# A change to a kernel

A Trainium2 kernel in raw Bass. Each change is traced through the code before it is run; then its result is given, and at the end why.

## The inputs

From the reference program:

~~~python
D_MODEL = 1024
BATCH = 1
SEQ = 1024
DEPTH = 2
DEC_BATCH = 8
DEC_SEQ = 8
PAST_LEN = 4096
PAGE_SIZE = 128
N_A = DEPTH // 2
N_B = DEPTH - N_A
CONV_W = 31
E_A = 2 * D_MODEL
HEAD_DIM = 64
N_HEADS = D_MODEL // HEAD_DIM
E_B = N_HEADS * HEAD_DIM
PLE_DIM = 256
Q_BLOCK = 128
F_BIAS_INIT = 3.0
EPS = 1e-6
kernel_name = 'yoco_conformer_fox_decode_step'
_drawn_inputs = setup_inputs
def setup_inputs(seed: int = 0) -> dict:
    key = jax.random.key(seed)
    ks = jax.random.split(key, 32)
    n_pages = PAST_LEN // PAGE_SIZE
    n_used = DEC_BATCH * n_pages
    n_pool = n_used + max(1, n_used // 4)
    f32 = jnp.float32
    def nrm(k, shape, scale):
        return jax.random.normal(k, shape, f32) * scale
    perm = jax.random.permutation(ks[0], n_pool)
    page_table = perm[:n_used].reshape(DEC_BATCH, n_pages).astype(jnp.int32)
    return {
        'x_prompt': nrm(ks[1], (BATCH, SEQ, D_MODEL), 1.0),
        'x_sample': nrm(ks[2], (DEC_BATCH, DEC_SEQ, D_MODEL), 1.0),
        'state_conv': nrm(ks[3], (N_A, DEC_BATCH, CONV_W - 1, E_A), 1.0),
        'cache_k': nrm(ks[4], (n_pool, PAGE_SIZE, N_HEADS, HEAD_DIM), 1.0),
        'cache_v': nrm(ks[5], (n_pool, PAGE_SIZE, N_HEADS, HEAD_DIM), 1.0),
        'cache_logf': jax.nn.log_sigmoid(F_BIAS_INIT + nrm(ks[6], (n_pool, PAGE_SIZE, N_HEADS), 1.0)),
        'page_table': page_table,
        'p_prompt': nrm(ks[7], (DEPTH, BATCH, SEQ, PLE_DIM), 1.0),
        'p_sample': nrm(ks[8], (DEPTH, DEC_BATCH, DEC_SEQ, PLE_DIM), 1.0),
        'a_norm': 1.0 + nrm(ks[9], (N_A, D_MODEL), 0.02),
        'a_w_in': nrm(ks[10], (N_A, D_MODEL, 3 * E_A), D_MODEL ** -0.5),
        'a_conv_w': nrm(ks[11], (N_A, CONV_W, E_A), CONV_W ** -0.5),
        'a_conv_b': nrm(ks[12], (N_A, E_A), 0.02),
        'a_ln_g': 1.0 + nrm(ks[13], (N_A, E_A), 0.02),
        'a_ln_b': nrm(ks[14], (N_A, E_A), 0.02),
        'a_w_out': nrm(ks[15], (N_A, E_A, D_MODEL), E_A ** -0.5),
        'kv_norm': 1.0 + nrm(ks[16], (D_MODEL,), 0.02),
        'kv_w': nrm(ks[17], (D_MODEL, 2 * E_B + N_HEADS), D_MODEL ** -0.5),
        'kv_k_norm': 1.0 + nrm(ks[18], (HEAD_DIM,), 0.02),
        'kv_f_bias': F_BIAS_INIT + nrm(ks[19], (N_HEADS,), 0.1),
        'b_norm': 1.0 + nrm(ks[20], (N_B, D_MODEL), 0.02),
        'b_w_q': nrm(ks[21], (N_B, D_MODEL, 2 * E_B), D_MODEL ** -0.5),
        'b_q_norm': 1.0 + nrm(ks[22], (N_B, HEAD_DIM), 0.02),
        'b_w_out': nrm(ks[23], (N_B, E_B, D_MODEL), E_B ** -0.5),
        'ple_w': nrm(ks[24], (DEPTH, PLE_DIM, D_MODEL), PLE_DIM ** -0.5),
        'ple_gate_w': nrm(ks[25], (DEPTH, D_MODEL, D_MODEL), D_MODEL ** -0.5),
    }
def setup_inputs(seed=0):
    import zlib
    import numpy as np
    out = dict(_drawn_inputs(seed))
    spreads = {}
    factors = {'cache_logf': 3.185,
     'a_conv_b': 4.768,
     'a_ln_g': 7.443,
     'a_ln_b': 8.0,
     'kv_norm': 2.84,
     'kv_k_norm': 2.833,
     'b_norm': 8.0,
     'b_q_norm': 8.0}
    for name, (base, spread) in spreads.items():
        noise = np.random.default_rng([zlib.crc32(name.encode()), seed]).standard_normal(out[name].shape)
        drawn = base * np.exp(spread * noise) if base else spread * noise
        out[name] = __import__('jax').numpy.asarray(drawn.astype(out[name].dtype))
    for name, factor in factors.items():
        out[name] = (out[name] * factor).astype(out[name].dtype)
    return out
~~~

## The kernel

This version passes the check below. Parts that the changes do not touch are left out, as marked.

~~~python
from contextlib import ExitStack
import concourse.bass as bass
from concourse import mybir
F32 = mybir.dt.float32
F32R = mybir.dt.float32r
BF16 = mybir.dt.bfloat16
I32 = mybir.dt.int32
ALU = mybir.AluOpType
ACT = mybir.ActivationFunctionType
AX_X = mybir.AxisListType.X
ds = bass.ds
P = 128
D = 1024
KD = D // P
SEQ = 1024
DB, DS = 8, 8
RS = DB * DS
R = SEQ + RS
RCH = [(0, 384), (384, 768), (768, R)]
EA = 2 * D
NCH = EA // P
CW = 31
HIST = CW - 1
H, HD = 16, 64
# ... lines 25 to 27 left out
PAST, PAGE = 4096, 128
NPG = PAST // PAGE
# ... lines 30 to 32 left out
USAMP = HIST + SEQ
SW = HIST + DS
UEXT = USAMP + DB * SW
NT = 9
NV = CW - NT
SLOT = 10 * P
U_CONV, U_OUT, U_PLE, U_F, U_K, U_Q, U_V, U_Z, U_W, U_TAIL = 0, 48, 64, 72, 73, 81, 89, 97, 105, 113
F_STEPS = 22
FCW = H * R // P
C_AN, C_KN, C_BN, C_LG, C_LB, C_K2, C_Q2, C_FB, C_EPS, C_EPQ, C_N = 0, 8, 16, 24, 40, 56, 57, 58, 59, 60, 61
B_ID, B_MD, B_SD, B_SP, B_MN, B_BF, B_M4, B_N = 0, 128, 256, 384, 640, 1152, 1152, 1408
TILE = 4352
def atleast(eng, sem, value):
    if not isinstance(value, int) or value > 0:
        eng.wait_ge(sem, value)
def flat(ap):
    return ap.rearrange("p a n -> p (a n)")
def build(nc, xT, pT, wA, wO, wP, wB, wW, cw, est, cst, fcon, bcon, ck, cv, clf, ptab,
          yT, cpT, csT, kT, vR, lfT):
    zT = nc.dram_tensor("zT_scr", (NCH, P, R), F32, kind="Internal").ap()
# ... lines 53 to 60 left out
    with ExitStack() as ctx:
        sbuf_base = (nc.sbuf_base + 31) // 32 * 32
        sbuf_end = nc.sbuf_usable_end
        class Map:
            def __init__(self, at):
                self.at = at
            def __call__(self, name, shape, dt=F32):
                n = 2 if dt == BF16 else 4
                for s in shape[1:]:
                    n *= s
                t = nc.alloc_sbuf_tensor_at(name, shape, dt, offset=self.at)
                self.at += (n + 31) // 32 * 32
                assert self.at <= sbuf_end, (name, self.at, sbuf_end)
                return t
        def sem(name):
            return ctx.enter_context(nc.semaphore(name))
        PS = ctx.enter_context(nc.psum_tensor("PS", [P, 8, 512], F32))
        CHAIN = PS[:, 5:8, :].rearrange("p a n -> p (a n)")[:, 0:R]
        m = Map(sbuf_base)
        CST = m("CST", [P, C_N])
        FCON = m("FCON", [P, 3, P])
        IDENT, ONES, BONES = FCON[:, 0, :], FCON[:, 1, :], FCON[:, 2, :]
# ... lines 83 to 94 stand in the diff
        at_c = m.at
        CC = m("CC", [P, NCH, R])
        at_r = m.at
        RAW = [m(f"RAW{s}", [P, SLOT]) for s in range(2)]
        WH = [m(f"WH{s}", [P, SLOT], F32R) for s in range(2)]
        WL = [m(f"WL{s}", [P, SLOT], F32R) for s in range(2)]
        XIN = Map(at_c)("XIN", [P, KD, R])
        m = Map(at_x)
# ... lines 103 to 114 stand in the diff
            a, c = Map(at_split), Map(at_rest)
            return (x, a(f"XH_{l}", [P, KD, R], F32R), a(f"XL_{l}", [P, KD, R], F32R), c(f"PR_{l}", [P, 2, R]),
                    c(f"PH_{l}", [P, 2, R], F32R), c(f"PL_{l}", [P, 2, R], F32R), c(f"SG_{l}", [P, R]),
                    c(f"T2_{l}", [P, R]))
        X2 = Map(at_x)("X2", [P, KD, R])
        X3 = Map(at_x)("X3", [P, KD, R])
        PLE_T = (ple_tiles(0, X2, at_h, at_c + TILE), ple_tiles(1, X3, at_c, at_h + KD * R * 4))
        RSTD2 = Map(at_c)("RSTD2", [P, R])
        m = Map(at_c + 9 * TILE)
# ... lines 124 to 129 left out
        GH = m("GH", [P, KD, R], F32R)
# ... lines 131 to 138 left out
        SC = Map(m.at)("SC", [P, PAST + P])
# ... lines 140 to 144 left out
        PTD = [m(f"PTD{s}", [P, GP, P]) for s in range(2)]
        VNW = m("VNW", [RS, D])
        BCON = m("BCON", [P, B_BF], BF16)
        QDA = m("QDA", [P, DB, PAIRS, 32])
# ... lines 149 to 161 left out
        PTN = m("PTN", [RS, P])
# ... lines 163 to 167 left out
        QI = [m(f"QI{s}", [P, 2, P], F32R) for s in range(4)]
# ... lines 169 to 175 left out
        KX = [Map(at_r)("KX0", [P, 2, SEQ], F32R), KX1]
        m = Map(at_r + 2 * SLOT * 4)
        KV += [m(f"KV{6 + s}", [P, GP // 2, D]) for s in range(2)]
        VP = [m("VP0", [P, NQ, P]), VP1]
        OPA = Map(at_h)("OPA", [P, PAIRS, R])
        OL = Map(at_h)("OL", [P, PAIRS, R], F32R)
        OH = Map(at_h + 4 * KD * R)("OH", [P, PAIRS, R], F32R)
        m = Map(at_r + 6 * SLOT * 4)
        KNW = m("KNW", [P, PAIRS, RS])
        OE = m("OE", [P, 2 * HD])
        s_con, s_pt = sem("con_in"), sem("ptab_in")
        s_xin = [sem(f"xin{k}") for k in range(KD)]
        s_raw = [sem(f"raw_in{s}") for s in range(2)]
        s_rawp = [sem(f"raw_by_pool{s}") for s in range(2)]
        s_hi, s_lo, s_unit = sem("whi"), sem("wlo"), sem("unit_done")
        s_sq0, s_st0, s_sd0, s_inv = sem("sq0"), sem("stat0"), sem("sd0"), sem("rstd_inverted")
# ... lines 192 to 202 stand in the diff
        s_xh, s_xl, s_prin, s_ph, s_pl = (sem(x) for x in ("x_hi", "x_lo", "p_in", "p_hi", "p_lo"))
        s_gate, s_sgp, s_t2, s_x2, s_sq2, s_ss2, s_st2, s_sd2 = (
            sem(x) for x in ("gate_mm", "gate_sig", "ple_prod", "x2", "sq2", "sumsq2", "stat2", "sd2"))
        s_gh, s_gl, s_gain = sem("x2_hi"), sem("x2_lo"), sem("weights_gained")
        s_zx, s_fx = sem("z_scaled"), sem("fl_scaled")
# ... lines 208 to 233 left out
        def paired(eng, n, body):
            for i in (0, 1):
                body(i, i, 0)
            with eng.Fori(1, n // 2 - 1) as i:
                body(2 * i, 0, i)
                body(2 * i + 1, 1, i)
            for i in (n - 2, n - 1):
                body(i, i % 2, i // 2)
        def at(t, i):
            return t[i] if isinstance(i, int) else t[ds(i, 1)].rearrange("x a b -> (x a) b")
        def tile(t, i):
            return t[:, i, :] if isinstance(i, int) else flat(t[:, ds(i, 1), :])
        def decode_rows(t):
            return t[:, SEQ:R].rearrange("p (b t) -> p b t", t=DS)
        def decode_window(ux, j):
            return ux[:, USAMP:UEXT].rearrange("p (b w) -> p b w", w=SW)[:, :, j:j + DS]
        def u_place(ux, r):
            a, b = RCH[r]
            if b <= SEQ:
                return [(ux[:, HIST + a:HIST + b], 0, b - a, False)]
            return [(ux[:, HIST + a:HIST + SEQ], 0, SEQ - a, False),
                    (decode_window(ux, HIST), SEQ - a, R - a, True)]
        def bank(st, r):
# ... lines 257 to 266 stand in the diff
        def unit_bank(st, r):
            return PS[:, UNIT_BANKS[st][r], :]
        def wb(u):
            if u == U_F:
# ... lines 271 to 315 left out
        def evacs(x, c=None):
# ... lines 317 to 319 left out
            before = sum(1 + (order[y // 2] >= 4) for y in range(t))
            return 24 * b + before + 1 + ((order[t // 2] >= 4) if c is None else c)
        @block.sync
        def _(sp):
            def raw(u, src, s, n=KD * P):
                atleast(sp, s_lo, u - 1)
                sp.dma_start(RAW[s][:, 0:n], src).then_inc(s_raw[s], 16)
            for k in range(KD):
                sp.dma_start(XIN[:, k, :], xT[:, k, :]).then_inc(s_xin[k], 16)
                if k == 0:
# ... lines 330 to 368 stand in the diff
            sp.dma_start(X2[:], xT).then_inc(s_x1in, 16)
            for u in range(U_OUT + 4, U_PLE):
                raw(u, wO[u - U_OUT], u % 2)
                late = u - U_OUT - 4
                if late < DB:
                    past_logf(late, 12, 4)
                else:
                    for b in (2 * (late - DB), 2 * (late - DB) + 1):
                        past_logf(b, NPG // 2 + 12, 4)
            for m in range(KD):
                u = U_PLE + m
                raw(u, wP[0, m], u % 2, SLOT)
                if m == 2:
                    sp.wait_ge(s_lfg, 16 * NPG * DB)
                    sp.wait_ge(s_unit, U_PLE - U_OUT)
# ... lines 384 to 387 left out
            def pages(h):
                g, s = h // 2, ring(h)
                b, t = g // 16, g % 16
                for kk in range(2):
                    j = NPG * b + GP * (t % NG) + 2 * (h % 2) + kk
                    page = sp.value_load(PTAB[0:1, j:j + 1], min_val=0, max_val=ck.shape[0] - 1)
                    if kk == 0:
# ... lines 395 to 398 left out
                        elif h == H_UNITS + 6:
                            sp.wait_ge(s_unit, U_W - U_OUT)
# ... lines 401 to 404 left out
                    sp.dma_start(KV[s][:, kk, :], at(ck if t < NG else cv, page)).then_inc(s_kv[s], 16)
# ... lines 406 to 467 left out
        def group(pe, st, s, xh, xl, nk, ready=None, first=True, last=True, off=0, base=0):
            for k in range(nk):
                if ready is not None:
                    pe.wait_ge(ready, base + k + 1 if first else nk + k + 1)
                kk = slice((off + k) * P, (off + k + 1) * P)
                for r, (a, b) in enumerate(RCH):
# ... lines 474 to 476 left out
                    mm = pe.matmul(out, WL[s][:, kk], xh[:, k, a:b], start=False, stop=last and k == nk - 1)
            return mm
        def colsum(pe, st, src, first=True, last=True, w=None):
            for r, (a, b) in enumerate(RCH):
                mm = pe.matmul(bank(st, r)[:, 0:b - a], ONES if w is None else w, src[:, a:b], start=first, stop=last)
            return mm
        @block.tensor
        def _(pe):
            pe.wait_ge(s_con, 32)
# ... lines 486 to 527 stand in the diff
                          ready=ready, first=half == 0, last=half == 1).then_inc(s_unit, 1)
            out0(0, 0, s_ml)
            out0(1, 1)
            with pe.Fori(1, 4) as i:
                out0(2 * i, 0)
                out0(2 * i + 1, 1)
            def ple(l, u0, free_gate, free_p):
                _, xh, xl, _, ph, pl = PLE_T[l][0:6]
                def unit(m, s, i):
                    first = isinstance(m, int) and m == 0
                    pe.wait_ge(s_lo, u0 + m + 1)
                    pe.wait_ge(*(free_gate if first else (s_sgp, KD * l + m)))
                    group(pe, 0, (u0 + s) % 2, xh, xl, KD, ready=s_xl if first else None,
                          base=KD * l).then_inc(s_gate, 1)
                    pe.wait_ge(*(free_p if first else (s_t2, KD * l + m)))
# ... lines 543 to 546 left out
            def main(u, st):
                w = u % 2
                pe.wait_ge(s_lo, u + 1)
                for k in range(KD):
                    if u == U_F:
                        pe.wait_ge(s_gl, k + 1)
                    if u == U_F and k == KD // 2:
                        pe.wait_ge(s_ss2, KD + 1)
                        pe.wait_ge(s_sgp, KD)
                        colsum(pe, 0, SS2).then_inc(s_st2, 1)
                    kk = slice(k * P, (k + 1) * P)
                    for r, (a, b) in enumerate(RCH):
# ... lines 559 to 561 left out
                        mm = pe.matmul(out, WL[w][:, kk], GH[:, k, a:b], start=False, stop=k == KD - 1)
                    if k == KD - 1:
                        mm.then_inc(s_unit, 1)
# ... lines 565 to 598 left out
            def decode_scores(b, t, x):
# ... lines 600 to 612 left out
                for p in (0, 2, 4, 6, 1, 3, 5, 7):
                    j = p // 2
                    mm = pe.matmul(PS[32 * j:32 * j + 32, 4, 256 * x:256 * x + 256], QDA[:, b, p, :],
                                   KV[ring(h)][:, :, P * p:P * p + P], start=False, stop=x == 1 and p % 2 == 1)
                mm.then_inc(s_dd, 1)
            def new_scores(b, ev):
# ... lines 619 to 625 left out
                for x in range(2):
                    for j in range(4):
                        p = 2 * j + x
                        mm = pe.matmul(PS[32 * j:32 * j + 32, 6, 0:RS], QDA[:, b, p, :], KNW[:, p, :],
# ... lines 630 to 644 left out
            def decode_transpose(b, j, ev):
# ... lines 646 to 648 left out
                for kk in range(GP):
                    mm = pe.transpose(PS[:, 6, P * kk:P * kk + P], SC[:, 512 * j + P * kk:512 * j + P * kk + P], IDENT)
# ... lines 651 to 688 left out
            def scores(b, i):
# ... lines 690 to 705 left out
                for wq, wk in ((0, 0), (0, 1), (1, 0)):
                    for c, a, e in chunks:
                        for hl in range(2):
                            rows = slice(HD * hl, HD * hl + HD)
                            mm = pe.matmul(PS[:, 2 * hl + c, 0:e - a], QI[q % 4][rows, wq, :], KX[par][rows, wk, a:e],
                                           start=False, stop=wq == 1)
                mm.then_inc(s_s, 2)
            def prompt_transpose(x):
                nb, hl = order[x % 16 // 2] + 1, x % 2
                pe.wait_ge(s_pn, x + 1)
                for c in range((nb + 3) // 4):
# ... lines 717 to 720 left out
                    for k in range(4 * c, min(nb, 4 * c + 4)):
                        mm = pe.transpose(PS[:, t_bank(x, c), P * (k % 4):P * (k % 4) + P],
                                          PP[hl][:, P * k:P * k + P], IDENT)
                    mm.then_inc(s_trp, 1)
            def prompt_pv(b, i):
# ... lines 726 to 729 left out
                for k in range(order[i] + 1):
                    for hl in range(2):
                        mm = pe.matmul(PS[HD * hl:HD * hl + HD, 7, 0:P], VP[b % 2][:, k, HD * hl:HD * hl + HD],
# ... lines 733 to 756 left out
            for m in range(KD):
                u = U_W + m
                pe.wait_ge(s_lo, u + 1)
# ... lines 760 to 763 left out
        def _(act):
            def hi(u, half_u, s, n=KD * P, conv=False, gained=False):
                if gained:
                    act.wait_ge(s_gain, u - U_F + 1)
                else:
                    act.wait_ge(s_raw[s], 16 * half_u + 16)
                if conv:
                    atleast(act, s_slot, conv_units(u - 2))
                else:
                    act.wait_ge(s_unit, u - 1 - U_OUT)
                act.activation(WH[s][:, 0:n], RAW[s][:, 0:n], ACT.Copy).then_inc(s_hi, 1)
            act.wait_ge(s_con, 32)
            for k in range(KD):
                act.wait_ge(s_xin[k], 16)
                atleast(act, s_st0, k - 1)
                act.activation(T0[k % 2][:], XIN[:, k, :], ACT.Square).then_inc(s_sq0, 1)
# ... lines 780 to 782 left out
            for r, (a, b) in enumerate(RCH):
                i = act.activation(RSTD0[:, a:b], bank(1, r)[:, 0:b - a], ACT.Sqrt, scale=1.0 / D,
                                   bias=CST[:, C_EPS:C_EPS + 1])
            i.then_inc(s_sd0, 1)
            for k in range(KD):
                act.wait_ge(s_t0, k + 1)
                act.activation(HH[:, k, :], T0[k % 2][:], ACT.Copy).then_inc(s_hh, 1)
            def sigmoid_b(n, s, fills, r):
                if r == 0:
# ... lines 792 to 798 stand in the diff
                if r == 0:
# ... lines 800 to 812 stand in the diff
                atleast(act, s_add, n * (NT - 1) + {0: -1, 1: 0, 2: 1}.get(q, q - 2))
                j = NV + q
                o = PROD[(s * NT + q) % 2]
                act.activation(o[:, 0:SEQ], UX[s][:, j:j + SEQ], ACT.Copy, scale=CWT[s][:, j:j + 1])
                act.activation(decode_rows(o), decode_window(UX[s], j), ACT.Copy,
                               scale=CWT[s][:, j:j + 1]).then_inc(s_prod, 1)
            act.wait_ge(s_pad, 2)
            for r in range(3):
                sigmoid_b(0, 0, 1, r)
# ... lines 822 to 870 stand in the diff
                    atleast(act, s_ml, n - 2)
                    act.activation(Y1[n % 3][:], T1[n % 2][:], ACT.Silu, bias=CST[:, C_LB + n:C_LB + n + 1],
                                   scale=CST[:, C_LG + n:C_LG + n + 1]).then_inc(s_y1, 1)
                if n > 0:
                    act.wait_ge(s_m, n)
                    act.activation(MH[:, n - 1, :], Y1[(n - 1) % 3][:], ACT.Copy).then_inc(s_mh, 1)
            with act.Fori(0, 7) as i:
                hi(2 * i + 50, i + 25, 0)
                hi(2 * i + 51, i + 25, 1)
            def hi_next(u0, s, i, n=KD * P, gained=True, less=0):
                hi(u0 + 2 * i + s + 1, i + (u0 + s + 1) // 2 - less, (u0 + s + 1) % 2, n, gained=gained)
            def square2(m):
                act.wait_ge(s_x2, m + 1)
                act.wait_ge(s_ss2, m + 1)
                act.activation(SQ2[:], tile(X2, m), ACT.Square).then_inc(s_sq2, 1)
            def p_hi(l):
                act.wait_ge(s_prin, 16 * (l + 1))
                for j in range(2):
                    act.activation(PLE_T[l][4][:, j, :], PLE_T[l][3][:, j, :], ACT.Copy).then_inc(s_ph, 1)
# ... lines 890 to 903 left out
            act.wait_ge(s_unit, U_PLE - U_OUT)
            act.dma_start(PLE_T[0][3][:], pT[0]).then_inc(s_prin, 16)
            for k in range(KD):
                act.wait_ge(s_x1, k + 1)
                act.activation(PLE_T[0][1][:, k, :], X2[:, k, :], ACT.Copy).then_inc(s_xh, 1)
# ... lines 909 to 926 left out
            for r, (a, b) in enumerate(RCH):
                g = act.activation(RSTD2[:, a:b], bank(0, r)[:, 0:b - a], ACT.Sqrt, scale=1.0 / D,
                                   bias=CST[:, C_EPS:C_EPS + 1])
            g.then_inc(s_sd2, 1)
            def norm(p):
                act.wait_ge(s_n, p + 1)
                atleast(act, s_kn, p)
                scale, eps = (1.0 / HD, C_EPS) if p < PAIRS else (1.0, C_EPQ)
                for r, (a, b) in enumerate(RCH):
                    g = act.activation(RS3[:, a:b], bank(0, r)[:, 0:b - a], ACT.Sqrt, scale=scale,
                                       bias=CST[:, eps:eps + 1])
# ... lines 938 to 1056 left out
            for k in range(PAIRS):
# ... lines 1058 to 1065 left out
                act.activation(OH[:, k, :], OPA[:, k, :], ACT.Copy).then_inc(s_oh, 1)
            for m in range(KD):
# ... lines 1068 to 1072 left out
                act.activation(PLE_T[1][1][:, m, :], X3[:, m, :], ACT.Copy).then_inc(s_xh, 1)
            act.wait_ge(s_unit, U_TAIL - U_OUT)
# ... lines 1075 to 1078 left out
        def _(pool):
            def lo(u, s, n=KD * P):
                pool.wait_ge(s_hi, u + 1)
                pool.tensor_tensor(WL[s][:, 0:n], RAW[s][:, 0:n], WH[s][:, 0:n].bitcast(F32),
                                   ALU.subtract).then_inc(s_lo, 1)
            lo(0, 0)
            lo(1, 1)
# ... lines 1086 to 1092 stand in the diff
                prompt, decode = UX[s][:, HIST:HIST + SEQ], decode_window(UX[s], HIST)
                pool.tensor_tensor(prompt, AS[:, 0:SEQ], prompt, ALU.mult)
                pool.tensor_tensor(decode, decode_rows(AS), decode, ALU.mult).then_inc(s_u, 1)
            def adds(n, s, qs):
                for q in qs:
                    pool.wait_ge(s_prod, n * NT + q + 1)
                    if q == 1:
                        atleast(pool, s_c, n)
                        pool.tensor_tensor(ACC[:], PROD[(s * NT) % 2][:], PROD[(s * NT + 1) % 2][:],
                                           ALU.add).then_inc(s_add, 1)
# ... lines 1103 to 1131 stand in the diff
                                   ALU.subtract).then_inc(s_ml, 1)
            with pool.Fori(0, 7) as i:
                lo(2 * i + 50, 0)
                lo(2 * i + 51, 1)
            def gains(u):
# ... lines 1137 to 1148 left out
            def add2(m):
                pool.wait_ge(s_sq2, m + 1)
                pool.wait_ge(s_ss2, m + 1)
                pool.tensor_tensor(SS2[:], SS2[:], SQ2[:], ALU.add).then_inc(s_ss2, 1)
# ... lines 1153 to 1266 left out
            def split_keys(b):
                pool.wait_ge(s_q[b % 2], 64 * (b // 2 + 1))
                hi, lo = KX[b % 2][:, 0, :], KX[b % 2][:, 1, :]
# ... lines 1270 to 1276 left out
            def split_queries(q):
                pool.wait_ge(s_qi[q % 4], 16 * (q // 4 + 1))
                hi, lo = QI[q % 4][:, 0, :], QI[q % 4][:, 1, :]
# ... lines 1280 to 1303 left out
            for x in range(N_SLOTS):
                b, t = x // 16, x % 16
                last = b == PAIRS - 1
# ... lines 1307 to 1338 left out
        def _(dve):
            dve.wait_ge(s_sd0, 1)
            dve.reciprocal(RSTD0[:], RSTD0[:]).then_inc(s_inv, 1)
            dve.wait_ge(s_inv, 1)
            for k in range(KD + 1):
# ... lines 1344 to 1347 left out
                if k > 0:
                    dve.wait_ge(s_hh, k)
                    dve.tensor_tensor(HL[:, k - 1, :], T0[(k - 1) % 2][:], HH[:, k - 1, :].bitcast(F32),
                                      ALU.subtract).then_inc(s_h, 1)
            def chunk(n, s, i):
                dve.wait_ge(s_u, n + 1)
                atleast(dve, s_c, n)
                w = CWT[s]
                for j in range(NV):
                    for part, (o, x) in enumerate(((CHAIN[:, 0:SEQ], UX[s][:, j:j + SEQ]),
                                                   (decode_rows(CHAIN), decode_window(UX[s], j)))):
                        if j == 0:
                            i = dve.tensor_scalar(o, x, w[:, 0:1], w[:, CW:CW + 1], ALU.mult, ALU.add)
                        else:
                            dve.wait_ge(s_tap, 2 * NV * n + 2 * (j - 1) + part + 1)
                            i = dve.scalar_tensor_tensor(out=o, in0=x, scalar=w[:, j:j + 1], in1=o,
                                                         op0=ALU.mult, op1=ALU.add)
                        i.then_inc(s_tap, 1)
                dve.wait_ge(s_tap, 2 * NV * (n + 1))
                dve.wait_ge(s_add, (n + 1) * (NT - 1))
# ... lines 1368 to 1373 stand in the diff
                dve.scalar_tensor_tensor(out=CC[:, n, :], in0=CHAIN, scalar=-1.0 / EA, in1=CC[:, n, :], op0=ALU.mult,
# ... lines 1375 to 1382 stand in the diff
                    dve.wait_ge(s_xc, n + 1)
                    dve.tensor_tensor(T1[n % 2][:], CHAIN, CC[:, n, :], ALU.mult).then_inc(s_t1, 1)
                if n > 0:
                    dve.wait_ge(s_y1, n)
                    dve.wait_ge(s_z1[(n - 1) % 2], 16 * ((n - 1) // 2 + 1))
                    dve.tensor_tensor(Y1[(n - 1) % 3][:], Y1[(n - 1) % 3][:], Z1[(n - 1) % 2][:],
                                      ALU.mult).then_inc(s_m, 1)
            dve.wait_ge(s_x1in, 16)
            def out0(m, st):
                dve.wait_ge(s_unit, U_OUT + 2 * m + 2 - U_OUT)
# ... lines 1393 to 1399 left out
            def ple(l, u0):
                sg, t2 = PLE_T[l][6:8]
                def unit(m, s, i):
                    dve.wait_ge(s_sgp, KD * l + m + 1)
                    atleast(dve, s_x2, KD * l + m)
                    dve.wait_ge(s_unit, u0 + m + 1 - U_OUT)
# ... lines 1406 to 1410 left out
                    dve.tensor_tensor(x, x, t2[:], ALU.add).then_inc(s_x2, 1)
# ... lines 1412 to 1422 left out
            def past_scan(q):
# ... lines 1424 to 1429 left out
                dve.tensor_tensor_scan(x, x, x, LFP[:, a - 1:a] if q else ZERO[:], ALU.add, ALU.bypass).then_inc(s_cum, 1)
# ... lines 1431 to 1447 left out
                                  ALU.subtract).then_inc(s_xl, 1)
            ple(0, U_PLE)
            for k in range(KD):
                dve.wait_ge(s_gh, k + 1)
# ... lines 1452 to 1458 stand in the diff
                    i = dve.tensor_tensor(out[0:p, a:b], unit_bank(st, r)[0:p, 0:b - a], RSTD2[0:p, a:b], ALU.mult)
                i.then_inc(done, 1)
            def norm(p):
                gain = C_K2 if p < PAIRS else C_Q2
                dve.wait_ge(s_rs, p + 1)
                dve.reciprocal(RS3[:], RS3[:]).then_inc(s_rc, 1)
# ... lines 1465 to 1469 left out
            def rows_first(m):
# ... lines 1471 to 1477 left out
                dve.tensor_copy(VNW[:, P * m:P * m + P], PS[0:RS, 2, 0:P]).then_inc(s_vr, 1)
# ... lines 1479 to 1483 left out
            def forget_series():
                dve.wait_ge(s_fe, 1)
                dve.tensor_scalar(S, E, 1.0, 2.0, ALU.mult, ALU.add).then_inc(s_f, 1)
                dve.wait_ge(s_f, 2)
                dve.reciprocal(S, S).then_inc(s_f, 1)
# ... lines 1489 to 1493 left out
                dve.tensor_scalar(A, S, 1.0 / 15, 0.0, ALU.mult, ALU.add).then_inc(s_f, 1)
# ... lines 1495 to 1564 left out
            def decode_heads(b):
                dve.wait_ge(s_to, b + 1)
                for x in range(2):
                    src = PS[HD * x:HD * x + HD, 6, 0:P].rearrange("p (j x q) -> p j x q", x=2, q=DS)[:, :, x, :]
# ... lines 1569 to 1686 left out
    conv = units(a_w_in[0]).reshape(3, NCH, P, D)
    conv = np.stack([conv[1], conv[0], conv[2]], 1).reshape(3 * NCH, P, D)
# ... lines 1689 to 1754 left out
~~~

## The check

Each version is built for the chip and then run in the instruction-level simulator with its race detector on. The run must end, and the outputs must be finite and agree with the reference within bounds. A version can fail by a data race, a semaphore race, a deadlock, NaN or inf, wrong values, a read of memory that it has not written, or a refusal by the build. The simulator fills memory that was never written with NaN and refuses most reads of bytes that still belong to an earlier tile.

## Change 1, to the kernel above

~~~diff
--- before.py
+++ after.py
@@ -83,12 +83,14 @@
         PTAB = m("PTAB", [1, DB * NPG], I32)
         at_x = m.at
         UX = [m(f"UX{s}", [P, UEXT]) for s in range(2)]
-        ZS = m("ZS", [P, R])
         PROD = [m(f"PROD{s}", [P, R]) for s in range(2)]
         ACC = m("ACC", [P, R])
-        CSUM = m("CSUM", [P, R])
         AS = m("AS", [P, R])
+        m = Map(at_x + 7 * TILE)
+        ZS = m("ZS", [P, R])
         CWT = [m(f"CWT{s}", [P, CW + 1]) for s in range(2)]
+        MST, SDT = m("MST", [P, NT]), m("SDT", [P, NT])
+        m = Map(at_x + 37248)
         at_h = m.at
         HH = m("HH", [P, KD, R], F32R)
         HL = m("HL", [P, KD, R], F32R)
@@ -103,12 +105,11 @@
         T0 = [m(f"T0{s}", [P, R]) for s in range(2)]
         RSTD0 = m("RSTD0", [P, R])
         m = Map(at_x)
-        MU = m("MU", [P, R])
         T1 = [m(f"T1{s}", [P, R]) for s in range(2)]
         Y1 = [m(f"Y1{s}", [P, R]) for s in range(3)]
         Z1 = [m(f"Z1{s}", [P, R]) for s in range(2)]
         assert m.at <= at_h
-        SQ1 = T1 + Y1[0:2]
+        SQ1 = T1 + Y1 + Z1[0:1]
         MH = Map(at_h)("MH", [P, NCH, R], F32R)
         ML = Map(at_c)("ML", [P, NCH, R], F32R)
         def ple_tiles(l, x, at_split, at_rest):
@@ -192,11 +193,12 @@
         s_t0, s_hh, s_h = sem("h_f32"), sem("h_hi"), sem("h_lo")
         s_est = [sem(f"est_in{s}") for s in range(2)]
         s_pad, s_u, s_zst, s_cst = (sem(x) for x in ("pad", "u", "z_out", "state_out"))
-        s_prod, s_add, s_tap, s_c, s_csum = (sem(x) for x in ("prod", "add", "tap", "conv", "csum"))
+        s_prod, s_add, s_tap, s_c = (sem(x) for x in ("prod", "add", "tap", "conv"))
         s_slot, s_eva = sem("slot_mm"), sem("slot_copied")
         s_mmu, s_xc, s_sq1, s_var, s_sd1 = (
             sem(x) for x in ("mu_mm", "xc", "sq1", "var_mm", "sd1"))
         s_sqp = sem("sq1_pairs")
+        s_mst, s_mcp, s_vcp, s_rst = (sem(x) for x in ("mean_sums", "mean_copied", "var_inverted", "rstd_spread"))
         s_t1, s_y1, s_m, s_mh, s_ml = (sem(x) for x in ("lnx", "lny", "m_f32", "m_hi", "m_lo"))
         s_z1 = [sem(f"z_in{s}") for s in range(2)]
         s_x1in, s_x1 = sem("x_in2"), sem("x1")
@@ -257,10 +259,21 @@
             return PS[:, 3 * st + r, :]
         def rows3(ap):
             return ap.rearrange("p (b t) -> p b t", t=DS)
-        SLOT_BANK = ((0, 1, 2), (3, 4, 0), (1, 2, 3))
-        SLOT_BACK = (4, 4, 4, 4, 9, 5, 5, 5, 5)
+        Z_WAITS = (0, 4, 8, 12, 15)
+        conv_order = []
+        for n in range(NCH):
+            conv_order += [(n, 0), (n, 1)]
+            if n not in Z_WAITS:
+                conv_order.append((n - sum(w < n for w in Z_WAITS), 2))
+        conv_order += [(n, 2) for n in range(NCH - len(Z_WAITS), NCH)]
+        place = {x: u for u, x in enumerate(conv_order)}
+        a_place = [place[n, 1] for n in range(NCH)]
+        MS, VS = 0, 16
+        TOK = [(c, min(P, R - P * c)) for c in range((R + P - 1) // P)]
         def slots(n, kind):
-            return 9 * n + 3 * kind
+            return 3 * place[n, kind]
+        def slot_bank(g):
+            return g % 4
         def conv_units(u):
             return 3 * (u + 1)
         UNIT_BANKS = ((0, 1, 2), (3, 5, 7))
@@ -330,39 +343,38 @@
                     sp.dma_start(CST[:], cst).then_inc(s_con, 16)
                     sp.dma_start(FCON[:], fcon).then_inc(s_con, 16)
                     sp.dma_start(PTAB[:], ptab).then_inc(s_pt, 16)
-            raw(0, wA[0], 0)
-            raw(1, wA[1], 1)
+            def conv_raw(u):
+                n, kind = conv_order[u] if u < U_OUT else (0, 0)
+                raw(u, wA[3 * n + kind] if u < U_OUT else wO[u - U_OUT], u % 2)
+            conv_raw(0)
+            conv_raw(1)
             sp.wait_ge(s_h, KD)
             for arr, dst in ((est, UX[0][:, USAMP:UEXT]), (cw, CWT[0][:])):
                 sp.dma_start(dst, arr[0]).then_inc(s_est[0], 16)
             for u in (2, 3, 4):
-                raw(u, wA[u], u % 2)
+                conv_raw(u)
             def past_logf(b, first, n):
                 with sp.Fori(first, first + n) as j:
                     page = sp.value_load(PTAB[0:1, ds(NPG * b + j, 1)], min_val=0, max_val=clf.shape[0] - 1)
                     sp.dma_start(lfG[ds(H * b, H), ds(j * PAGE, PAGE)], at(clf, page)).then_inc(s_lfg, 16)
             sp.wait_ge(s_pt, 16)
-            def chunk(n, s, i):
+            for n in range(NCH):
+                s = n % 2
                 sp.wait_ge(s_u, n + 1)
-                sp.dma_start(at(cpT, n), UX[s][:, USAMP - HIST:USAMP]).then_inc(s_cst, 16)
-                sp.dma_start(at(csT, n), UX[s][:, USAMP:UEXT]).then_inc(s_cst, 16)
-                if not (isinstance(n, int) and n == NCH - 1):
+                sp.dma_start(cpT[n], UX[s][:, USAMP - HIST:USAMP]).then_inc(s_cst, 16)
+                sp.dma_start(csT[n], UX[s][:, USAMP:UEXT]).then_inc(s_cst, 16)
+                if n < NCH - 1:
                     atleast(sp, s_cst, 32 * n)
                     atleast(sp, s_c, n)
-                    sp.dma_start(UX[1 - s][:, USAMP:UEXT], at(est, n + 1)).then_inc(s_est[1 - s], 16)
-                    sp.dma_start(CWT[1 - s][:], at(cw, n + 1)).then_inc(s_est[1 - s], 16)
-                for j in (5, 6, 7):
-                    u = 3 * n + j
-                    if not (isinstance(u, int) and u == U_OUT + 4):
-                        if isinstance(u, int) and u >= U_OUT:
-                            raw(u, wO[u - U_OUT], (s + j) % 2)
-                        else:
-                            raw(u, at(wA, u), (s + j) % 2)
-                    past_logf(i, NPG // 2 * s + 4 * (j - 5), 4)
-            paired(sp, NCH, chunk)
-            sp.wait_ge(s_zst, 16 * NCH)
-            sp.wait_ge(s_mmu, 1)
+                    sp.dma_start(UX[1 - s][:, USAMP:UEXT], est[n + 1]).then_inc(s_est[1 - s], 16)
+                    sp.dma_start(CWT[1 - s][:], cw[n + 1]).then_inc(s_est[1 - s], 16)
+                for u in range(a_place[n] + 4, a_place[n + 1] + 4 if n < NCH - 1 else U_OUT + 4):
+                    conv_raw(u)
+                for j in range(3):
+                    past_logf(n // 2, NPG // 2 * s + 4 * j, 4)
+            sp.wait_ge(s_var, 10)
             for n in range(NCH):
+                sp.wait_ge(s_zst, 16 * NCH)
                 atleast(sp, s_m, n - 1)
                 sp.dma_start(Z1[n % 2][:], zT[n]).then_inc(s_z1[n % 2], 16)
             sp.wait_ge(s_ml, NCH)
@@ -486,42 +498,71 @@
             for k in range(KD):
                 pe.wait_ge(s_sq0, k + 1)
                 colsum(pe, 1, T0[k % 2], k == 0, k == KD - 1).then_inc(s_st0, 1)
-            def chunk(n, s, i):
-                first = isinstance(n, int) and n == 0
-                for kind in range(3):
-                    w = (s + kind) % 2
-                    pe.wait_ge(s_lo, 3 * n + kind + 1)
-                    for r, (a, b) in enumerate(RCH):
-                        back = SLOT_BACK[3 * kind + r]
-                        atleast(pe, s_eva, slots(n, kind) + r - back + 1)
-                        if first and kind == 1 and r == 0:
-                            pe.wait_ge(s_sd0, 1)
-                        out = PS[:, SLOT_BANK[kind][r], 0:b - a]
-                        for k in range(KD):
-                            if first and kind == 0 and r == 0:
-                                pe.wait_ge(s_h, k + 1)
-                            kk = slice(k * P, (k + 1) * P)
-                            pe.matmul(out, WH[w][:, kk], HH[:, k, a:b], start=k == 0, stop=False)
-                            pe.matmul(out, WH[w][:, kk], HL[:, k, a:b], start=False, stop=False)
-                            mm = pe.matmul(out, WL[w][:, kk], HH[:, k, a:b], start=False, stop=k == KD - 1)
-                        mm.then_inc(s_slot, 1)
-            paired(pe, NCH, chunk)
-            pe.wait_ge(s_csum, NCH + 1)
+            def conv_slots(u, rs):
+                pe.wait_ge(s_lo, u + 1)
+                for r in rs:
+                    a, b = RCH[r]
+                    g = 3 * u + r
+                    atleast(pe, s_eva, g - 3)
+                    if g == 3:
+                        pe.wait_ge(s_sd0, 1)
+                    out = PS[:, slot_bank(g), 0:b - a]
+                    for k in range(KD):
+                        if g == 0:
+                            pe.wait_ge(s_h, k + 1)
+                        kk = slice(k * P, (k + 1) * P)
+                        pe.matmul(out, WH[u % 2][:, kk], HH[:, k, a:b], start=k == 0, stop=False)
+                        pe.matmul(out, WH[u % 2][:, kk], HL[:, k, a:b], start=False, stop=False)
+                        mm = pe.matmul(out, WL[u % 2][:, kk], HH[:, k, a:b], start=False, stop=k == KD - 1)
+                    mm.then_inc(s_slot, 1)
+            def token_sums(src, at, first, last):
+                for c, n in TOK[7:0:-1] + TOK[8:] + TOK[:1]:
+                    mm = pe.matmul(PS[0:n, 4, at + c:at + c + 1], src[:, P * c:P * c + n], ONES[:, 0:1],
+                                   start=first and c == 7, stop=last and c == 0)
+                return mm
+            def mean_sums(n):
+                pe.wait_ge(s_c, n + 1)
+                mm = token_sums(CC[:, n, :], MS, n == 0, n == NCH - 1)
+                if n == NCH - 1:
+                    mm.then_inc(s_mst, 1)
+            def spread(src):
+                for c, n in TOK:
+                    mm = pe.matmul(CHAIN[:, P * c:P * c + n], src[0:n, c:c + 1].to_broadcast([n, P]), IDENT[0:n, 0:n],
+                                   start=True, stop=True)
+                return mm
+            def var_pair(p):
+                pe.wait_ge(s_sqp, p + 1)
+                token_sums(SQ1[2 * p % 6], VS, p == 0, False).then_inc(s_var, 1)
+            for u, (n, kind) in enumerate(conv_order[:U_OUT - 2]):
+                conv_slots(u, range(3))
+                if kind == 1 and n >= 2:
+                    mean_sums(n - 2)
+                if u == a_place[NCH - 1] + 1:
+                    mean_sums(NCH - 2)
+            conv_slots(U_OUT - 2, (0,))
+            mean_sums(NCH - 1)
+            pe.wait_ge(s_mcp, 1)
+            spread(MST).then_inc(s_mmu, 1)
+            conv_slots(U_OUT - 2, (1, 2))
+            for r in range(3):
+                var_pair(r)
+                conv_slots(U_OUT - 1, (r,))
+            for p in range(3, 6):
+                var_pair(p)
+            for n in range(12, NCH):
+                pe.wait_ge(s_sq1, n + 1)
+                token_sums(SQ1[n % 6], VS, False, n == NCH - 1).then_inc(s_var, 1)
+            pe.wait_ge(s_vcp, 1)
+            spread(SDT).then_inc(s_rst, 1)
             pe.wait_ge(s_eva, 9 * NCH)
-            pe.wait_ge(s_c, NCH)
-            for a, b in ((0, 512), (512, 1024), (1024, R)):
-                mm = pe.matmul(CHAIN[:, a:b], ONES, CSUM[:, a:b], start=True, stop=True)
-            mm.then_inc(s_mmu, 1)
-            for p in range(NCH // 2):
-                pe.wait_ge(s_sqp, p + 1)
-                colsum(pe, 0, SQ1[2 * (p % 2)], p == 0, p == NCH // 2 - 1).then_inc(s_var, 1)
             def out0(m, st, ready=None):
                 for half in range(2):
                     u = U_OUT + 2 * m + half
                     pe.wait_ge(s_lo, u + 1)
                     if half == 0:
                         if isinstance(m, int) and m < 2:
-                            pe.wait_ge(*((s_sd1, 1), (s_t1, NCH))[m])
+                            if m == 1:
+                                pe.wait_ge(s_t1, NCH)
                         else:
                             pe.wait_ge(s_x1, m - 1)
                     group(pe, st, half, MH[:, KD * half:KD * half + KD, :], ML[:, KD * half:KD * half + KD, :], KD,
@@ -792,7 +833,7 @@
                     act.wait_ge(s_est[s], 32 * fills)
                 act.wait_ge(s_slot, slots(n, 0) + r + 1)
                 for dst, x, y, dec in u_place(UX[s], r):
-                    src = PS[:, SLOT_BANK[0][r], x:y]
+                    src = PS[:, slot_bank(slots(n, 0) + r), x:y]
                     i = act.activation(dst, rows3(src) if dec else src, ACT.Sigmoid)
                 i.then_inc(s_eva, 1)
             def copy_a(n, r):
@@ -800,13 +841,26 @@
                     atleast(act, s_u, n)
                 a, b = RCH[r]
                 act.wait_ge(s_slot, slots(n, 1) + r + 1)
-                act.activation(AS[:, a:b], PS[:, SLOT_BANK[1][r], 0:b - a], ACT.Copy).then_inc(s_eva, 1)
+                act.activation(AS[:, a:b], PS[:, slot_bank(slots(n, 1) + r), 0:b - a], ACT.Copy).then_inc(s_eva, 1)
             def silu_z(n, r):
                 if r == 0:
                     atleast(act, s_zst, 16 * n)
                 a, b = RCH[r]
                 act.wait_ge(s_slot, slots(n, 2) + r + 1)
-                act.activation(ZS[:, a:b], PS[:, SLOT_BANK[2][r], 0:b - a], ACT.Silu).then_inc(s_eva, 1)
+                act.activation(ZS[:, a:b], PS[:, slot_bank(slots(n, 2) + r), 0:b - a], ACT.Silu).then_inc(s_eva, 1)
+                if r == 2:
+                    act.wait_ge(s_eva, slots(n, 2) + 3)
+                    act.dma_start(zT[n], ZS[:]).then_inc(s_zst, 16)
+            def conv_hi(u):
+                hi(u, u // 2, u % 2, conv=True)
+            def empty(u, r):
+                n, kind = conv_order[u]
+                if kind == 0:
+                    sigmoid_b(n, n % 2, n // 2 + 1, r)
+                elif kind == 1:
+                    copy_a(n, r)
+                else:
+                    silu_z(n, r)
             def product(n, s, q):
                 if q == 0:
                     act.wait_ge(s_u, n + 1)
@@ -822,49 +876,69 @@
             hi(2, 1, 0, conv=True)
             for r in range(3):
                 copy_a(0, r)
-            def chunk(n, s, i):
-                last = isinstance(n, int) and n == NCH - 1
-                hu = [3 * i + (3 * s + j) // 2 for j in (3, 4, 5)]
-                hi(3 * n + 3, hu[0], (s + 3) % 2, conv=True)
+            def square1(n):
+                if n == 0:
+                    act.wait_ge(s_mmu, 1)
+                    act.wait_ge(s_cst, 32 * NCH)
+                act.wait_ge(s_xc, n + 1)
+                if n >= 6:
+                    act.wait_ge(s_var, n // 2 - 2)
+                act.activation(SQ1[n % 6][:], CC[:, n, :], ACT.Square).then_inc(s_sq1, 1)
+            for n in range(NCH):
+                s, u = n % 2, a_place[n] + 1
+                three = n == NCH - 1 or a_place[n + 1] == u + 2
+                conv_hi(u + 1)
                 product(n, s, 0)
                 product(n, s, 1)
-                silu_z(n, 0)
+                empty(u, 0)
                 product(n, s, 2)
-                silu_z(n, 1)
+                empty(u, 1)
                 product(n, s, 3)
-                silu_z(n, 2)
-                act.wait_ge(s_eva, slots(n, 2) + 3)
-                act.dma_start(at(zT, n), ZS[:]).then_inc(s_zst, 16)
-                hi(3 * n + 4, hu[1], (s + 4) % 2, conv=True)
+                empty(u, 2)
+                conv_hi(u + 2)
                 product(n, s, 4)
-                if last:
-                    for q in range(5, NT):
-                        product(n, s, q)
-                    return
-                sigmoid_b(n + 1, 1 - s, i + 1 + s, 0)
-                product(n, s, 5)
-                sigmoid_b(n + 1, 1 - s, i + 1 + s, 1)
-                product(n, s, 6)
-                sigmoid_b(n + 1, 1 - s, i + 1 + s, 2)
-                hi(3 * n + 5, hu[2], (s + 5) % 2, conv=True)
-                product(n, s, 7)
-                copy_a(n + 1, 0)
-                product(n, s, 8)
-                copy_a(n + 1, 1)
-                copy_a(n + 1, 2)
-            paired(act, NCH, chunk)
-            act.wait_ge(s_mmu, 1)
-            act.wait_ge(s_cst, 32 * NCH)
-            act.wait_ge(s_zst, 16 * NCH)
-            for n in range(NCH):
-                act.wait_ge(s_xc, n + 1)
-                atleast(act, s_var, n // 2 - 1)
-                act.activation(SQ1[n % 4][:], CC[:, n, :], ACT.Square).then_inc(s_sq1, 1)
-            act.wait_ge(s_var, NCH // 2)
-            for r, (a, b) in enumerate(RCH):
-                i = act.activation(MU[:, a:b], bank(0, r)[:, 0:b - a], ACT.Sqrt, scale=1.0 / EA,
-                                   bias=CST[:, C_EPS:C_EPS + 1])
-            i.then_inc(s_sd1, 1)
+                if three:
+                    empty(u + 1, 0)
+                    product(n, s, 5)
+                    empty(u + 1, 1)
+                    product(n, s, 6)
+                    empty(u + 1, 2)
+                    conv_hi(u + 3)
+                    product(n, s, 7)
+                    empty(u + 2, 0)
+                    product(n, s, 8)
+                    empty(u + 2, 1)
+                    empty(u + 2, 2)
+                else:
+                    product(n, s, 5)
+                    product(n, s, 6)
+                    empty(u + 1, 0)
+                    product(n, s, 7)
+                    empty(u + 1, 1)
+                    empty(u + 1, 2)
+                    product(n, s, 8)
+            conv_hi(U_OUT - 1)
+            empty(U_OUT - 2, 0)
+            for n in range(2):
+                square1(n)
+            empty(U_OUT - 2, 1)
+            for n in range(2, 4):
+                square1(n)
+            empty(U_OUT - 2, 2)
+            conv_hi(U_OUT)
+            for r in range(3):
+                for n in range(4 + 2 * r, 6 + 2 * r):
+                    square1(n)
+                empty(U_OUT - 1, r)
+            for n in range(10, 12):
+                square1(n)
+            conv_hi(U_OUT + 1)
+            for n in range(12, NCH):
+                square1(n)
+            act.wait_ge(s_var, 10)
+            act.activation(SDT[:, 0:8], PS[:, 4, VS:VS + 8], ACT.Sqrt, scale=1.0 / EA, bias=CST[:, C_EPS:C_EPS + 1])
+            act.activation(SDT[0:RS, 8:9], PS[0:RS, 4, VS + 8:VS + 9], ACT.Sqrt, scale=1.0 / EA,
+                           bias=CST[0:RS, C_EPS:C_EPS + 1]).then_inc(s_sd1, 1)
             for n in range(NCH + 1):
                 if n < NCH:
                     act.wait_ge(s_t1, n + 1)
@@ -1086,7 +1160,6 @@
             pool.wait_ge(s_h, KD)
             for s in range(2):
                 pool.memset(UX[s][:, 0:HIST], 0.0).then_inc(s_pad, 1)
-            pool.memset(CSUM[:], 0.0).then_inc(s_csum, 1)
             lo(2, 0)
             def gated(n, s):
                 pool.wait_ge(s_eva, slots(n, 1) + 3)
@@ -1103,29 +1176,30 @@
                     else:
                         pool.wait_ge(s_add, n * (NT - 1) + q - 1)
                         pool.tensor_tensor(ACC[:], ACC[:], PROD[(s * NT + q) % 2][:], ALU.add).then_inc(s_add, 1)
-            def csum(n):
-                pool.wait_ge(s_c, n + 1)
-                pool.wait_ge(s_csum, n + 1)
-                src = tile(CC, n)
-                pool.tensor_tensor(CSUM[:], CSUM[:], src, ALU.add).then_inc(s_csum, 1)
-            def chunk(n, s, i):
-                last = isinstance(n, int) and n == NCH - 1
-                gated(n, s)
-                lo(3 * n + 3, (s + 3) % 2)
-                if not (isinstance(n, int) and n == 0):
-                    csum(n - 1)
+            def square_pair(p):
+                pool.wait_ge(s_sq1, 2 * p + 2)
+                a, b = SQ1[2 * p % 6], SQ1[2 * p % 6 + 1]
+                pool.tensor_tensor(a[:], a[:], b[:], ALU.add).then_inc(s_sqp, 1)
+            gated(0, 0)
+            for n in range(NCH):
+                s, u = n % 2, a_place[n] + 1
+                lo(u + 1, (u + 1) % 2)
                 adds(n, s, range(1, 3))
-                lo(3 * n + 4, (s + 4) % 2)
+                lo(u + 2, (u + 2) % 2)
                 adds(n, s, range(3, 6))
-                if not last:
-                    lo(3 * n + 5, (s + 5) % 2)
-                adds(n, s, range(6, NT))
-            paired(pool, NCH, chunk)
-            csum(NCH - 1)
-            for p in range(NCH // 2):
-                pool.wait_ge(s_sq1, 2 * p + 2)
-                a, b = SQ1[2 * (p % 2)], SQ1[2 * (p % 2) + 1]
-                pool.tensor_tensor(a[:], a[:], b[:], ALU.add).then_inc(s_sqp, 1)
+                if n == NCH - 1 or a_place[n + 1] == u + 2:
+                    lo(u + 3, (u + 3) % 2)
+                adds(n, s, range(6, NT - 1))
+                if n < NCH - 1:
+                    gated(n + 1, 1 - s)
+                adds(n, s, range(NT - 1, NT))
+            lo(U_OUT - 1, (U_OUT - 1) % 2)
+            square_pair(0)
+            square_pair(1)
+            lo(U_OUT, U_OUT % 2)
+            for p in range(2, 6):
+                square_pair(p)
+            lo(U_OUT + 1, (U_OUT + 1) % 2)
             for n in range(NCH):
                 pool.wait_ge(s_mh, n + 1)
                 pool.tensor_tensor(ML[:, n, :], Y1[n % 3][:], MH[:, n, :].bitcast(F32),
@@ -1368,6 +1442,9 @@
                 o = tile(CC, n)
                 dve.tensor_tensor(o, CHAIN, ACC[:], ALU.add).then_inc(s_c, 1)
             paired(dve, NCH, chunk)
+            dve.wait_ge(s_mst, 1)
+            dve.tensor_copy(MST[:, 0:8], PS[:, 4, MS:MS + 8])
+            dve.tensor_copy(MST[0:RS, 8:9], PS[0:RS, 4, MS + 8:MS + 9]).then_inc(s_mcp, 1)
             dve.wait_ge(s_mmu, 1)
             for n in range(NCH):
                 dve.wait_ge(s_c, n + 1)
@@ -1375,8 +1452,9 @@
                                          op1=ALU.add).then_inc(s_xc, 1)
             dve.wait_ge(s_sd1, 1)
             dve.wait_ge(s_xc, NCH)
-            dve.reciprocal(CHAIN, MU[:]).then_inc(s_inv, 1)
-            dve.wait_ge(s_inv, 2)
+            dve.reciprocal(SDT[:, 0:8], SDT[:, 0:8])
+            dve.reciprocal(SDT[0:RS, 8:9], SDT[0:RS, 8:9]).then_inc(s_vcp, 1)
+            dve.wait_ge(s_rst, 1)
             for n in range(NCH + 1):
                 if n < NCH:
                     atleast(dve, s_y1, n - 1)
@@ -1452,7 +1530,7 @@
                 dve.tensor_tensor(GL[:, k, :], X2[:, k, :], GH[:, k, :].bitcast(F32), ALU.subtract).then_inc(s_gl, 1)
             dve.wait_ge(s_sd2, 1)
             dve.reciprocal(RSTD2[:], RSTD2[:]).then_inc(s_inv, 1)
-            dve.wait_ge(s_inv, 3)
+            dve.wait_ge(s_inv, 2)
             def scaled(out, u, st, done, p=P):
                 dve.wait_ge(s_unit, u + 1 - U_OUT)
                 for r, (a, b) in enumerate(RCH):
~~~

### Trace

1. Hunks in order.
 - Memory map: ZS moves to `at_x + 7 * TILE`, CSUM goes, MST/SDT are new, at_h is pinned at `at_x + 37248`.
 - MU goes; SQ1 becomes T1, Y1 and Z1[0] (six buffers).
 - Semaphores: s_csum goes; s_mst, s_mcp, s_vcp, s_rst come.
 - `conv_order` reorders the 48 units; slots rotate over banks 0-3; bank 4 takes the sums MS and VS.
 - Sync: unrolled loop, new raw schedule, Z1 loads after `s_var` 10.
 - PE: conv_slots, token_sums, spread.
 - ACT: new interleave, square1, SDT.
 - Pool: gated moved ahead of the last add; square_pair.
 - DVE: MST copies, SDT reciprocals, `s_inv` 3 becomes 2.

2. Map. UEXT = 1054+304 = 1358, so each UX pads to 5440 bytes. PROD starts at 10880, ACC at 19584, AS at 23936 and ends at 28288. ZS takes 30464-34816, CWT runs to 35072, MST and SDT to 35200, below 37248. The old sum was 36992+256 = 37248, so at_h is unmoved. The seven T1/Y1/Z1 tiles end at 30464, just under ZS.
 Does PROD[0] (10880-15232) hit RSTD0 (8704-13056)? Products wait on `s_u`, gated runs after `pool.wait_ge(s_h, KD)`, and RSTD0's readers precede s_h. Closed.

3. Unit order. Z_WAITS gives z units 0 to 10 inside the loop and 11 to 15 at the end: 32+11+5 = 48, with z indices ascending. a_place is 1,3,6,9,12,14,17,20,23,25,28,31,34,36,39,42. Host layout places b, a, z at 3n+kind, which `wA[3 * n + kind]` matches. ZS reuse waits `s_zst` 16*n, correct because z ascends.

4. ACT coverage. n=0: u=2, not three, empties 2 and 3. n=1: u=4, empties 4,5,6. n=4: u=13, empties 13,14. n=15: u=43, empties 43,44,45; then 46 and 47 follow. Every slot is emptied in place order, so `atleast(pe, s_eva, g - 3)` frees bank g%4 from slot g-4. hi covers 3,4 then 5,6,7 up to 46, then 47,48,49, then the Fori from 50. lo covers the same numbers. Raws: 0-4, 5,6, ... , 46-51, then 52 onward. All counts agree.

5. Does gated before the last add deadlock? Pool does adds 6 and 7, waits for copy_a(n+1), then adds product 8. In the three case ACT issues product 8 before the last copies; it needs `s_add` at 8n+6, already given. In the other case product 8 follows the copies and needs the same value. Product (n+1,0) needs `s_u` n+2, which precedes the last add. No cycle. lo(u+3) needs hi(u+3), after product 6, which needs add 4, and pool has done adds to 5. Closed.

6. Early sigmoid at n=4: unit 13 writes UX[1] after product 1. It waits on s_est, whose DMA follows `s_cst` 128 and `s_c` 4. Sync reaches that after raws 13-15; raw 15 needs lo(13), done in chunk 3. The last raw of an iteration, a_place[n+1]+3, needs lo(a_place[n+1]+1), which chunk n supplies in both shapes. Closed.

7. PE means. mean_sums(n-2) after a unit n waits `s_c` n-1; chunk n-2 finishes with evacuations only to a unit n-1. Indices 0-13 in the loop, 14 after unit 43, 15 after slot 138. ACT at that point runs conv_hi(47), needing unit 45 done, then empties slot 138 and waits s_mmu. PE does slot 138, mean_sums(15), `s_mcp`, spread, so s_mmu arrives without slots 139-140. No cycle.

8. Bank 4 accumulation. token_sums starts once, at c=7 with n=128, over all four quadrants. The Trainium skill's PSUM page says that such a first matmul clears the bits of the whole bank over the quadrants written, so c=6..1, 8, 0 overwrite at their new columns and later chunks add. Stale bits from the input-norm sums in bank 4 are cleared too. The VS start clears MS's bits only, after MST is copied. Was the old reader of bank 4 finished? Slot 3 waits `s_sd0`, and mean_sums comes later. DVE reads bank 4 while PE waits `s_mcp`; ACT reads it after `s_var` 10 while PE waits `s_vcp`. No collision.

9. Operands. token_sums: lhsT [128,n], rhs [128,1], out [n,1], one sum per token. spread: lhsT [n,128] broadcast, rhs identity [n,n], out [128,n], each within one bank. MST column 8 is written on rows 0-63 and read only there; SDT likewise. The mean's -1/EA stays in DVE's step, the variance's 1/EA in Sqrt. `to_broadcast` as a stationary operand is a step of 0 in the free dimension; the Trainium skill does not forbid it.
 The DVE copy pair and the reciprocal pair raise only the second instruction's semaphore, to a PE that reads both. Does the second imply the first? The Trainium skill calls VectorE's queue strict FIFO, and its Vector page says that the next op does not start until the pipe empties; the two ops of each pair start on the same quadrants. So the second's completion covers the first.

10. Squares. They begin after `s_mmu` (hence s_c 16, all PROD/ACC/AS use over) and `s_cst` 512. Reuse: n=6 waits s_var 1, n=8 waits 2, n=10 waits 3, n=12 waits 4, n=14 waits 5; each is the pair that last used the buffer. Tail on PE: pair 0, slot 141, pair 1, slot 142 (needs eva 139), pair 2, slot 143 (needs 140), pairs 3-5, singles 12-15: s_var totals 10. ACT has squares 0-5 out before it needs slot 141, and conv_hi(48) needs 141 slots, given earlier. Pool's lo(48) stands after pair 1 and hi(48) after square 3. Raw 51 needs lo(49), after pair 5; nothing before `s_var` 10 needs Sync again. No cycle.

11. After. Z1 loads wait for `s_var` 10 (Z1[0] was SQ1[5]) and `s_zst` 256. DVE waits `s_xc` 16 before s_vcp, so the second spread may overwrite CHAIN. T1 writes follow s_rst. MH overwrites HH only after unit 47, through s_var. out0(0) loses its s_sd1 wait, but banks 0-2 are freed by `s_eva` 144; out0(1) on banks 3-5 waits `s_t1` 16, past s_sd1 and CHAIN's last read. s_inv is now raised once fewer, matching 2. Left-out lines that name s_inv cannot be checked.

12. Forecast: no printed line yields a fault. The riskiest access is the shared accumulation in bank 4, closed by `start=first and c == 7` on all quadrants; the riskiest wait is the s_mmu handoff, closed by mean_sums(15), `s_mcp` and spread standing before unit 47. The remaining doubt is builder acceptance of the broadcast weight. A pass is expected.

Verdict before the run: it passes the check (chance of passing: 80 in 100).

### Result

The version passed the check. It also gave the right result on a Trainium2 chip.

## Why change 1 passed

A near version failed with a data race:

~~~text
PsumBankConflict: PSUM bank conflict (core 0): PE WRITE(PS) and the earlier DVE WRITE(PS) both use PSUM bank 7, partitions 0-31, and nothing orders them: the earlier instruction is DVE instruction #90 and engine PE is only synchronized with DVE instructions through #62.
[cut]
~~~

From that version to this one:

~~~diff
--- before.py
+++ after.py
@@ -269,10 +269,10 @@
         place = {x: u for u, x in enumerate(conv_order)}
         a_place = [place[n, 1] for n in range(NCH)]
-        MS, VS = 448, 464
+        MS, VS = 0, 16
         TOK = [(c, min(P, R - P * c)) for c in range((R + P - 1) // P)]
         def slots(n, kind):
             return 3 * place[n, kind]
         def slot_bank(g):
-            return g % 5
+            return g % 4
         def conv_units(u):
             return 3 * (u + 1)
@@ -504,6 +504,6 @@
                     a, b = RCH[r]
                     g = 3 * u + r
-                    atleast(pe, s_eva, g - 4)
-                    if u == 1 and r == 0:
+                    atleast(pe, s_eva, g - 3)
+                    if g == 3:
                         pe.wait_ge(s_sd0, 1)
                     out = PS[:, slot_bank(g), 0:b - a]
@@ -517,7 +517,7 @@
                     mm.then_inc(s_slot, 1)
             def token_sums(src, at, first, last):
-                for c, n in TOK:
-                    mm = pe.matmul(PS[0:n, 7, at + c:at + c + 1], src[:, P * c:P * c + n], ONES[:, 0:1],
-                                   start=first, stop=last)
+                for c, n in TOK[7:0:-1] + TOK[8:] + TOK[:1]:
+                    mm = pe.matmul(PS[0:n, 4, at + c:at + c + 1], src[:, P * c:P * c + n], ONES[:, 0:1],
+                                   start=first and c == 7, stop=last and c == 0)
                 return mm
             def mean_sums(n):
@@ -937,6 +937,6 @@
                 square1(n)
             act.wait_ge(s_var, 10)
-            act.activation(SDT[:, 0:8], PS[:, 7, VS:VS + 8], ACT.Sqrt, scale=1.0 / EA, bias=CST[:, C_EPS:C_EPS + 1])
-            act.activation(SDT[0:RS, 8:9], PS[0:RS, 7, VS + 8:VS + 9], ACT.Sqrt, scale=1.0 / EA,
+            act.activation(SDT[:, 0:8], PS[:, 4, VS:VS + 8], ACT.Sqrt, scale=1.0 / EA, bias=CST[:, C_EPS:C_EPS + 1])
+            act.activation(SDT[0:RS, 8:9], PS[0:RS, 4, VS + 8:VS + 9], ACT.Sqrt, scale=1.0 / EA,
                            bias=CST[0:RS, C_EPS:C_EPS + 1]).then_inc(s_sd1, 1)
             for n in range(NCH + 1):
@@ -1444,6 +1444,6 @@
             paired(dve, NCH, chunk)
             dve.wait_ge(s_mst, 1)
-            dve.tensor_copy(MST[:, 0:8], PS[:, 7, MS:MS + 8])
-            dve.tensor_copy(MST[0:RS, 8:9], PS[0:RS, 7, MS + 8:MS + 9]).then_inc(s_mcp, 1)
+            dve.tensor_copy(MST[:, 0:8], PS[:, 4, MS:MS + 8])
+            dve.tensor_copy(MST[0:RS, 8:9], PS[0:RS, 4, MS + 8:MS + 9]).then_inc(s_mcp, 1)
             dve.wait_ge(s_mmu, 1)
             for n in range(NCH):
~~~

The easiest place to break is the PSUM bank that holds the running token sums. `CHAIN = PS[:, 5:8, :]...[0:R]` has 1088 columns, so it fills banks 5 and 6 and columns 0-63 of bank 7. `mean_sums` runs while DVE is already on later conv taps, because `pe.wait_ge(s_c, n + 1)` orders PE only after chunk n.

The near version put the sums in `PS[0:n, 7, ...]` at columns 448 and up. The columns were disjoint, but the bank was shared. The message names a PE write and DVE instruction #90 in bank 7, with PE synchronized only through #62. The pair is likely a token-sum matmul and a later tap's write to `decode_rows(CHAIN)`. The message's rule is the bank, and the Trainium skill's PSUM page agrees: two engines collide by bank and quadrant, not by address.

Here the matmul writes `PS[0:n, 4, ...]`. Bank 4 is free because `return g % 4` keeps the slots in banks 0-3, with `atleast(pe, s_eva, g - 3)` to match.

The near version also had `start=first` on every column. By that page each start clears the bits of the earlier columns, so most of chunk 0's sums would be overwritten (not run). `start=first and c == 7` clears once, over all four quadrants.

The trace in hindsight. Step 8 was right about the start: one at c=7, then order 6..1, 8, 0. Its "No collision" names only the MST and SDT reads; the concurrent tap writes to `CHAIN` in banks 5-7, the near version's fault, were never compared with bank 4.

Step 9 is false in "the next op does not start until the pipe empties": the Vector page adds "A next op that is not held starts earlier", and equal start quadrants point to not held. The passing run shows that the checker accepts the second instruction's increment for the pair; the chip run gave the right result.

Step 2 leaned on left-out lines for RSTD0's readers, step 11 on no left-out line naming `s_inv`. The result settles the builder's acceptance of the broadcast weight.

To carry over. When a change adds a PSUM accumulator that runs beside another engine's work, list every bank of the flattened views in use at that time, and check that only one matmul starts each accumulated bank and quadrant while its sums are still being added to.
